# A change to a kernel

A Trainium2 kernel in raw Bass. Each change is traced through the code before it is run; then its result is given, and at the end why.

## The inputs

From the reference program:

~~~python
D_MODEL = 2048
BATCH = 1
SEQ = 512
DEPTH = 1
HEAD_DIM = 64
DIFF_HEADS = D_MODEL // 4 // (2 * HEAD_DIM)
FOX_HEADS = D_MODEL // 4 // HEAD_DIM
NSA_HEADS = D_MODEL // 2 // HEAD_DIM
NSA_GROUPS = 4
NSA_HPG = NSA_HEADS // NSA_GROUPS
CMP_BLOCK = 32
CMP_STRIDE = 16
CMP_HIDDEN = 256
SEL_BLOCK = 64
SEL_TOPK = 16
WINDOW = 512
QBLK = 128
NUM_BUCKETS = 32
MAX_DISTANCE = 128
N_GROUPS = 8
EXPERTS_PER_GROUP = 8
N_EXPERTS = N_GROUPS * EXPERTS_PER_GROUP
TOP_K_EXPERTS = 2
D_EXPERT = D_MODEL // 8
MOE_CHUNK = 128
RMS_EPS = 1e-6
NEG_INF = -1e30
SEL_FORCE = 1e4
D_IN = sum(SPLIT_SIZES)
D_MIX = DIFF_HEADS * 2 * HEAD_DIM + FOX_HEADS * HEAD_DIM + NSA_HEADS * HEAD_DIM
kernel_name = "hybrid_diff_fox_nsa_hmoe"
_drawn_inputs = setup_inputs
def setup_inputs(seed: int = 0) -> dict:
    key = jax.random.key(seed)
    ks = jax.random.split(key, 24)
    def nrm(k, shape, scale):
        return jax.random.normal(k, shape, jnp.float32) * scale
    return {
        "x": nrm(ks[0], (BATCH, SEQ, D_MODEL), 1.0),
        "ln1": 1.0 + nrm(ks[1], (DEPTH, D_MODEL), 0.02),
        "w_in": nrm(ks[2], (DEPTH, D_MODEL, D_IN), D_MODEL ** -0.5),
        "diff_lambda": nrm(ks[3], (DEPTH, 4, HEAD_DIM), 0.1),
        "diff_subln": 1.0 + nrm(ks[4], (DEPTH, 2 * HEAD_DIM), 0.02),
        "fox_bf": 1.0 + 3.0 * jax.random.uniform(ks[5], (DEPTH, FOX_HEADS), jnp.float32),
        "cmp_pos_k": nrm(ks[6], (DEPTH, CMP_BLOCK, HEAD_DIM), 0.1),
        "cmp_w1_k": nrm(ks[7], (DEPTH, CMP_BLOCK * HEAD_DIM, CMP_HIDDEN), (CMP_BLOCK * HEAD_DIM) ** -0.5),
        "cmp_w2_k": nrm(ks[8], (DEPTH, CMP_HIDDEN, HEAD_DIM), CMP_HIDDEN ** -0.5),
        "cmp_pos_v": nrm(ks[9], (DEPTH, CMP_BLOCK, HEAD_DIM), 0.1),
        "cmp_w1_v": nrm(ks[10], (DEPTH, CMP_BLOCK * HEAD_DIM, CMP_HIDDEN), (CMP_BLOCK * HEAD_DIM) ** -0.5),
        "cmp_w2_v": nrm(ks[11], (DEPTH, CMP_HIDDEN, HEAD_DIM), CMP_HIDDEN ** -0.5),
        "t5_table": nrm(ks[12], (NUM_BUCKETS, DIFF_HEADS + NSA_HEADS), 0.5),
        "w_out": nrm(ks[13], (DEPTH, D_MIX, D_MODEL), D_MIX ** -0.5),
        "ln2": 1.0 + nrm(ks[14], (DEPTH, D_MODEL), 0.02),
        "router_group_w": nrm(ks[15], (DEPTH, D_MODEL, N_GROUPS), D_MODEL ** -0.5),
        "router_group_b": nrm(ks[16], (DEPTH, N_GROUPS), 0.01),
        "router_expert_w": nrm(ks[17], (DEPTH, D_MODEL, N_EXPERTS), D_MODEL ** -0.5),
        "router_expert_b": nrm(ks[18], (DEPTH, N_EXPERTS), 0.01),
        "w_gate": nrm(ks[19], (DEPTH, N_EXPERTS, D_MODEL, D_EXPERT), D_MODEL ** -0.5),
        "w_up": nrm(ks[20], (DEPTH, N_EXPERTS, D_MODEL, D_EXPERT), D_MODEL ** -0.5),
        "w_down": nrm(ks[21], (DEPTH, N_EXPERTS, D_EXPERT, D_MODEL), D_EXPERT ** -0.5),
        "ln_f": 1.0 + nrm(ks[22], (D_MODEL,), 0.02),
    }
def setup_inputs(seed=0):
    import zlib
    import numpy as np
    out = dict(_drawn_inputs(seed))
    spreads = {}
    factors = {'diff_lambda': 8.0,
     'diff_subln': 13.616,
     'cmp_pos_k': 42.181,
     'router_group_b': 16.552,
     'router_expert_b': 27.818,
     'ln_f': 7.974,
     'cmp_w1_k': 2.998,
     'cmp_w2_k': 2.75,
     'cmp_pos_v': 4.65,
     'ln2': 5.193}
    for name, (base, spread) in spreads.items():
        noise = np.random.default_rng([zlib.crc32(name.encode()), seed]).standard_normal(out[name].shape)
        drawn = base * np.exp(spread * noise) if base else spread * noise
        out[name] = __import__('jax').numpy.asarray(drawn.astype(out[name].dtype))
    for name, factor in factors.items():
        out[name] = (out[name] * factor).astype(out[name].dtype)
    return out
~~~

## The kernel

This version passes the check below. Parts that the changes do not touch are left out, as marked.

~~~python
import math
from contextlib import ExitStack
import numpy as np
import concourse.bass as bass
from concourse import mybir
F32 = mybir.dt.float32
F32R = mybir.dt.float32r
BF16 = mybir.dt.bfloat16
I32 = mybir.dt.int32
U32 = mybir.dt.uint32
ALU = mybir.AluOpType
ACT = mybir.ActivationFunctionType
# ... lines 13 to 15 left out
T = 512
NT = T // P
KT = D // P
HD = 64
# ... lines 20 to 33 left out
N_GROUPS = 8
PER_GROUP = 8
E_ALL = N_GROUPS * PER_GROUP
D_EXPERT = D // 8
# ... lines 38 to 42 left out
assert min(SEL_TOPK, T // SEL_BLOCK) == T // SEL_BLOCK and WINDOW >= T
_SIZES = (512, 512, 512, 512, 512, 512, FOX_HEADS, 1024, 256, 256, 256, 256, 256, 256, 3 * NSA_HEADS)
(AQ, AK, AV, BQ, BK, BV, BF, CQ, CKC, CVC, CKS, CVS, CKW, CVW, CG) = [sum(_SIZES[:i]) for i in range(15)]
D_IN = sum(_SIZES)
# ... lines 47 to 64 left out
NSA_STEPS = [step for qb in range(NT)
             for step in [("cmp", 0, qb)] + [(kind, pair, qb) for pair in range(2)
# ... lines 67 to 69 left out
assert DIFF_HEADS == UNITS and FOX_HEADS == 2 * UNITS and GROUPS == UNITS
# ... lines 71 to 81 left out
    for g, (kind, u) in enumerate(HEADS):
# ... lines 83 to 92 left out
COLUMNS = column_tiles()
# ... lines 94 to 99 left out
LANDED = [16 * sum(LOADS[i] for i in range(n % RING, n + 1, RING)) for n in range(ALL_WEIGHTS)]
def stagings(n, on_act):
    g, name, _ = COLUMNS[n]
# ... lines 103 to 109 left out
STAGED_A = [sum(stagings(i, True) for i in range(n)) for n in range(ALL_TILES + 1)]
STAGED_V = [sum(stagings(i, False) for i in range(n)) for n in range(ALL_TILES + 1)]
TURNED = [sum(COLUMNS[i][1] in ("misc", "v") for i in range(n)) for n in range(ALL_TILES + 1)]
def fillings():
    out = [([], []) for _ in range(len(ALL))]
    for g in range(len(HEADS) - 1):
        lo, hi = max(START[g] - LOOK, 0), START[g + 1] - LOOK
        slots = [(n, half) for n in range(lo, hi) for half in range(2 if len(STEPS[HEADS[g][0]]) == NT else 1)]
        if len(slots) < 4:
            (n, half), last = slots[0], slots[-1]
            for i in range(FIRST[g + 1], FIRST[g + 2]):
                out[n][half].append((i, 0, KT, False))
                n, half = last
# ... lines 123 to 127 left out
        turns = sum(COLUMNS[i][1] == "v" for i in tiles)
        places, at = len(slots) - turns, 0
        for j, i in enumerate(tiles):
            parts = (j + 1) * places // len(tiles) - j * places // len(tiles)
            assert parts > 0
# ... lines 133 to 140 left out
        assert at == len(slots)
# ... lines 142 to 149 left out
def split_parts():
# ... lines 151 to 157 left out
                ends[tile] = z
    out = {place: [] for place in places}
    for i in range(SPLIT_V, ALL_TILES):
        window = [z for z in range(ends[i - 2] + (2 if COLUMNS[i - 2][1] == "k" else 1), begins[i]) if places[z][0] < NSA0 or places[z][1] == 1]
        window = window[:-1] if len(window) > 3 else window
        for part in range(4):
            out[places[window[part * len(window) // 4]]].append((i, part))
    return out
SPLIT_V = FIRST[9] + 1
SPLITS = split_parts()
OUT_V = ALL_TILES + NT + 1
for a in range(NT + 1):
    for part in range(4):
        step = OUT_FIRST - LOOK * 2 + part if a == 0 else OUT_FIRST + NT * (a - 1) + min(part, 2)
        SPLITS[step, 1].append((ALL_TILES + a, part))
PASSES = T // CAP
PER = PER_GROUP
SLOTS = 6
CHUNKS = 3 * E_ALL
# ... lines 177 to 189 stand in the diff
    return None if n in ONCE else n if n < SLOTS else (n - len(ONCE)) % FAST_SLOTS
def loads_before(n):
    return sum(signals_of(i) for i in range(n) if slot_of(i) == slot_of(n))
def signals_of(n):
    return 4 if any(n in pair for pair in QUARTERED) else 1
# ... lines 195 to 201 stand in the diff
    p = np.arange(P)
    c[:, C_IDENT:C_IDENT + P] = np.eye(P, dtype=np.float32)
    c[:, C_TRI:C_TRI + TRI_W] = p[:, None] <= np.arange(TRI_W)[None, :] - 3 * P
    rel = 2 * P - 1 - np.arange(STRIP)
    half = BUCKETS // 2
    n = np.maximum(rel, 0)
    nf = np.maximum(n, half).astype(np.float32)
    large = half + (np.log(nf / np.float32(half)) / np.float32(math.log(MAX_DISTANCE / half))
                    * np.float32(BUCKETS - half)).astype(np.int32)
    bucket = np.where(n < half, n, np.minimum(large, BUCKETS - 1))
    strip = np.zeros((BUCKETS + 1, STRIP), np.float32)
    seen = rel >= 0
    strip[bucket[seen], np.arange(STRIP)[seen]] += 1.0
    strip[BUCKETS - 1, seen] -= 1.0
    strip[BUCKETS, ~seen] = 1.0
    c[:BUCKETS + 1, C_BUCKET:C_BUCKET + STRIP] = strip
    t = np.arange(T).reshape(NT, P)
    end = CMP_STRIDE * np.arange(CMP_PAD) + CMP_BLOCK - 1
    valid = (end[None, None, :] <= t[:, :, None]) & (np.arange(CMP_PAD) < N_CMP)
# ... lines 221 to 229 left out
class Chain:
    def __init__(self, eng, sem):
        self.eng, self.sem, self.base, self.reg, self.per, self.local = eng, sem, 0, None, 0, 0
    def loop(self, reg, per):
        self.reg, self.per, self.local = reg, per, 0
    def end(self, trips):
        assert self.local == self.per, (self.local, self.per)
# ... lines 237 to 246 left out
class Fence:
    def __init__(self, eng, sem):
        self.eng, self.sem = eng, sem
    def __call__(self, *counts):
        if not all(isinstance(x, int) for x in counts):
# ... lines 252 to 256 left out
VALUES = [sum(step[1] != "cmp" for step in ALL[:n]) for n in range(ALL_STEPS + 1)]
V_COPIES = [sum(step[1] not in ("cmp", "diff") for step in ALL[:n]) for n in range(ALL_STEPS + 1)]
OUTS = [sum(step[1] in ("diff", "fox", "win", "both") for step in ALL[:n]) for n in range(ALL_STEPS + 1)]
def hybrid_block_moe_kernel(nc, x_in, ln1, w_in, diff_lambda, diff_subln, fox_bf, cmp_pos_k, cmp_w1_k,
# ... lines 261 to 263 left out
    with ExitStack() as ctx:
# ... lines 265 to 268 left out
        def sem(name):
            return ctx.enter_context(nc.semaphore(name))
# ... lines 271 to 273 left out
        KB = 256
# ... lines 275 to 316 left out
        chunk = [region(a, D_EXPERT * KT) for a in (AT0 + 12 * KB, AT0 + 28 * KB, AT0 + 44 * KB, X0, X0 + 16 * KB, RING0,
# ... lines 318 to 387 left out
        own_weight = [tiny(1) for _ in range(2)]
# ... lines 389 to 405 left out
        spread = [region(AT0 + 4 * KB + KB // 2 + k * P, P, memory=rounded) for k in range(2)]
        logits = region(AT0 + 4 * KB + KB // 2, NT, N_GROUPS + E_ALL)
        tops = region(AT0 + 5 * KB + 3 * KB // 4, 2, NT, E_ALL)
        top1, top2 = tops[:, 0], tops[:, 1]
        marks = region(AT0 + 7 * KB + 3 * KB // 4, 2, NT, 2 * E_ALL)
        e_log = region(RING0 + 24 * KB, NT, E_ALL)
        cand = region(RING0 + 25 * KB, NT, E_ALL)
        cand2 = region(RING0 + 25 * KB, 2, NT, E_ALL)
        slots1 = region(RING0 + 27 * KB, NT, E_ALL)
        strip_sb = region(AT0 + 4 * KB, STRIP)
        negc_sb = region(AT0 + 6 * KB, T)
        banks = psum("banks", [P, 8, T])
        S = banks[:, 0:4, :].rearrange("p (a b) t -> p a b t", a=2)
        PT = banks[:, 4:6, :]
        O = banks[:, 6, :].rearrange("p (a b c) -> p a b c", a=2, b=2)
        PJ = banks[:, 7, :]
        acc = banks[:, 0:4, :]
        first_banks = (banks[:, 6, :], PJ, banks[:, 2, :], banks[:, 3, :])
        def half_places(g, h):
            return (whole_banks if h or g else first_banks, TURN4)
        RSTD = D_EXPERT + 2 * CAP
        whole_banks = (banks[:, 6, :], PJ, PT[:, 0, :], PT[:, 1, :])
# ... lines 428 to 433 stand in the diff
            return g * 2 * KT if fast(c) else (c * N_GROUPS + g) * KT + N_GROUPS * KT
        def copies_ahead(c, g):
            return g * KT if fast(c) else (c * N_GROUPS + g) * (KT // 2) + N_GROUPS * KT // 2
        def begins_all(c, g):
            return isinstance(c, int) and isinstance(g, int) and g == 0
        unit0 = {FIRST[0] + 1: S[:, 0, 0, :], FIRST[0] + 2: S[:, 1, 0, :]}
        lam_tmp = sb("lam_tmp", [P, 2, HD])
        g_tmp = sb("g_tmp", [P, 6, NT, N_GROUPS])
        r_tmp = sb("r_tmp", [P, 12, NT])
        own_tops = sb("own_tops", [P, 2, NT, PER_GROUP])
        revi = sb("revi", [P, E_ALL])
        tok_m = sb("tok_m", [P, NT])
        rank_f = sb("rank_f", [P, 2, NT])
        group_hot = sb("group_hot", [P, NT, N_GROUPS], BF16)
        chosen = sb("chosen", [P, NT, E_ALL], BF16)
        ones_b = sb("ones_b", [P, P], BF16)
        before_b = sb("before_b", [P, P], BF16)
        ident_in, warm_ready = sem("ident_in"), sem("warm_ready")
        consts_in, smalls_in, w1_in = sem("consts_in"), sem("smalls_in"), sem("w1_in")
# ... lines 453 to 475 left out
        outs_ready, out_done = sem("outs_ready"), sem("out_done")
        diff_ready, diff_turned, diff_high, diff_low = (sem("diff_ready"), sem("diff_turned"), sem("diff_high"),
                                                        sem("diff_low"))
        mix_high, mix_low = sem("mix_high"), sem("mix_low")
        wo_ready, wo_added = sem("wo_ready"), sem("wo_added")
        part_ready, part_added = sem("part_ready"), sem("part_added")
        rw_in, rw_ready = sem("rw_in"), sem("rw_ready")
        row2_sum, rstd2_ready = sem("row2_sum"), sem("rstd2_ready")
        x2_stored, x2_transposed, x2_copied = sem("x2_stored"), sem("x2_transposed"), sem("x2_copied")
        logits_ready, g_max, g_exped, e_diff, e_exped = (sem("logits_ready"), sem("g_max"), sem("g_exped"),
                                                         sem("e_diff"), sem("e_exped"))
        group_ready, cums_ready, row_hot_ready, rows_ready2, idx_ready = (
            sem("group_ready"), sem("cums_ready"), sem("row_hot_ready"), sem("rows_ready2"), sem("idx_ready"))
        chosen_ready, ranks_ready, most_ready = sem("chosen_ready"), sem("ranks_ready"), sem("most_ready")
        slots1_ready, slots_ready, marks_ready, spread_ready = (sem("slots1_ready"), sem("slots_ready"),
                                                                sem("marks_ready"), sem("spread_ready"))
        g_copied, xg_in, out_landed = sem("g_copied"), [sem(f"xg_in{b}") for b in range(2)], sem("out_landed")
        rstd_copied, own_slots, pick_ready, picked = (sem("rstd_copied"), sem("own_slots"),
                                                           sem("pick_ready"), sem("picked"))
        xT_a, xT_v = sem("xT_a"), sem("xT_v")
        ex_in = [sem(f"ex_in{s}") for s in range(FAST_SLOTS)]
        piece_in, tail_in = [sem(f"piece_in{k}") for k in range(4)], [sem(f"tail_in{m}") for m in range(2)]
        half_down, first_spread = sem("half_down"), sem("first_spread")
        quarter_used = sem("quarter_used")
        once_in = sem("once_in")
        gu_done, silu_done, hid_done = sem("gu_done"), sem("silu_done"), sem("hid_done")
        hid_transposed, hidT_done, down_done = sem("hid_transposed"), sem("hidT_done"), sem("down_done")
        y_a, y_v, spread_built, spread_done = sem("y_a"), sem("y_v"), sem("spread_built"), sem("spread_done")
        acc_added, acc_squared, f_sum, f_ms, f_root, f_rec, f_out = (
            sem("acc_added"), sem("acc_squared"), sem("f_sum"), sem("f_ms"), sem("f_root"), sem("f_rec"), sem("f_out"))
        lnf_in = sem("lnf_in")
        pe_fence, pool_fence = sem("pe_fence"), sem("pool_fence")
        dve_chain = sem("dve_chain")
        w_cols = w_in[0].rearrange("(p k) n -> p k n", k=KT)
        wo_rows = w_out[0].rearrange("(c k p) n -> p c k n", p=P, k=4)
        gate_rows = w_gate[0].rearrange("e (p k) n -> p e (k n)", p=P)
        up_rows = w_up[0].rearrange("e (p k) n -> p e (k n)", p=P)
        down_rows = w_down[0].rearrange("e (p k) n -> p e (k n)", k=2)
        x_rows = x_in[0].rearrange("(t p) d -> p t d", p=P)
        out_rows = out[0]
        def weights_used(eng, n):
            m, j = divmod(n - ALL_TILES - NT, 3)
            if n < ALL_TILES:
# ... lines 519 to 529 left out
        def _(sp):
# ... lines 531 to 544 left out
            assert len(smalls) == N_SMALLS
            def load(n):
# ... lines 547 to 556 left out
            for t in range(NT):
# ... lines 558 to 561 left out
                if t == 1:
                    load(0)
            for n in range(1, RING):
                load(n)
# ... lines 566 to 572 left out
            for n in range(RING, FIRST[0] + 2):
                load(n)
# ... lines 575 to 579 left out
            for n in range(FIRST[0] + 2, FIRST[1] + 3):
                load(n)
# ... lines 582 to 589 left out
            for n in range(FIRST[1] + 3, ALL_TILES):
# ... lines 591 to 594 left out
                load(n)
            sources = (gate_rows, up_rows, down_rows)
            def load_chunk(n):
                e, kind = LOAD_ORDER[n]
                s = slot_of(n)
                sp.dma_start(chunk[s], sources[kind][:, e, :]).then_inc(ex_in[s], 16)
            def load_quarters(pair):
                for k in range(4):
                    part = slice(k * KT // 4 * D_EXPERT, (k + 1) * KT // 4 * D_EXPERT)
                    for n in pair:
                        e, kind = LOAD_ORDER[n]
                        s = slot_of(n)
# ... lines 607 to 611 left out
                        sp.dma_start(chunk[s][:, part], sources[kind][:, e, part]).then_inc(ex_in[s], 16)
            def chunk_used(n):
                e, kind = user_before(n)
                sp.wait_ge(down_done if kind == 2 else gu_done, e + 1)
# ... lines 616 to 619 left out
            for n in range(ALL_TILES, ALL_WEIGHTS):
# ... lines 621 to 627 left out
                if n == ALL_TILES + NT + RING + 1:
# ... lines 629 to 632 left out
                    load_chunk(0)
                if n == ALL_TILES + NT + RING + 4:
                    load_chunk(1)
                    store_x2(0)
                if n == ALL_TILES + NT + RING + 7:
                    store_x2(1)
            store_x2(2)
            sp.wait_ge(wo_ready, NT * NT)
            store_x2(NT - 1)
            for n in range(2, SLOTS):
                load_chunk(n)
            sp.wait_ge(x2_stored, 16 * NT)
            sp.wait_ge(x2_transposed, 4 * NT)
            sp.wait_ge(row2_sum, NT * NT)
            load_chunk(SLOTS + len(ONCE) + 1)
            sp.wait_ge(xg_in[0], 16)
            for k in range(2):
                half = slice(k * KT // 2 * D_EXPERT, (k + 1) * KT // 2 * D_EXPERT)
                e, kind = LOAD_ORDER[ONCE[0]]
                sp.dma_start(second_gate[k], sources[kind][:, e, half]).then_inc(once_in, 16)
            sp.wait_ge(logits_ready, 1)
# ... lines 654 to 676 stand in the diff
                    for b in range(2):
                        e = c * E_ALL + i * 2 + b
                        nxt = bass.ds(i * 2 + (b + 2), 1)
                        sp.wait_ge(gu_done, e + 1)
                        for kind in range(3):
                            if kind == 2:
                                sp.wait_ge(down_done, e + 1)
                            sp.dma_start(chunk[3 * b + kind].rearrange("p (a n) -> p a n", a=1), sources[kind][:, nxt, :])\
                              .then_inc(ex_in[3 * b + kind], 16)
            sp.wait_ge(most_ready, 1)
            most = sp.value_load(most_i[0:1, 0:1], min_val=0, max_val=T)
            with sp.If(most > CAP):
                with sp.Fori(1, PASSES + 1) as c:
                    sp.wait_ge(gu_done, c * E_ALL)
                    sp.wait_ge(down_done, c * E_ALL)
                    for n in range(SLOTS):
                        sp.dma_start(chunk[n], sources[n % 3][:, n // 3, :]).then_inc(ex_in[n], 16)
                    expert_loads(c)
                sp.wait_ge(out_landed, 16 * N_GROUPS * (PASSES + 1))
# ... lines 696 to 698 left out
        def _(pool):
# ... lines 700 to 710 left out
            def gather(c, g, i, b):
                pool.wait_ge(idx_ready, c + 1)
                pool.wait_ge(out_landed, 16 * (c * N_GROUPS + g - 1) if not isinstance(g, int) or g > 0 else 16 * N_GROUPS * c)
# ... lines 714 to 733 left out
            def pool_pass(c):
                gather(c, 0, 0, 0)
                if isinstance(c, int):
# ... lines 737 to 753 left out
        def _(pe):
            mm = nc.tensor.matmul
# ... lines 756 to 768 left out
            def project_half(tokens, lo, hi):
                for k in range(lo, hi):
                    for i, (w, h) in enumerate(((w_high[0], hT_high), (w_low[0], hT_high), (w_high[0], hT_low))):
                        ins = mm(PJ[0:MISC, tokens], w[:, k, 0:MISC], h[:, k, tokens],
# ... lines 773 to 785 left out
            def project(n, out, lo, hi, width=P):
# ... lines 787 to 791 left out
                for k in range(lo, hi):
                    for i, (w, h) in enumerate(((high, hT_high), (low, hT_high), (high, hT_low))):
                        ins = mm(out, w[:, k, 0:width], h[:, k, :], start=k == 0 and i == 0, stop=k == KT - 1 and i == 2)
# ... lines 795 to 812 left out
            mm(Oflat[0:T5_HEADS, 0:STRIP], tab_sb[:], consts[0:BUCKETS + 1, C_BUCKET:C_BUCKET + STRIP],
# ... lines 814 to 825 left out
            for t in range(NT):
                for i in range(t + 1):
                    ins = mm(PT[:, 0, t * FOX_HEADS:(t + 1) * FOX_HEADS], tri[:, 3 * P:4 * P] if i == t else ones,
# ... lines 829 to 833 left out
            for a in range(4):
                kv, half = a // 2, a % 2
                for k in range(KT):
                    ins = mm(H[:, a, :], w1[kv][:, k, half * P:(half + 1) * P],
# ... lines 838 to 846 left out
            for half in range(2):
                ins = mm(Oflat[:, 0:GROUPS * N_CMP], w2k_sb[:, half, :, :].rearrange("p a d -> p (a d)"),
                         gl_h[:, 0, half, :], start=half == 0, stop=half == 1)
            for g in range(GROUPS):
                for half in range(2):
                    ins = mm(Oflat[0:N_CMP, P + g * HD:P + (g + 1) * HD], gl_h[:, 1, half, g * N_CMP:(g + 1) * N_CMP],
# ... lines 853 to 856 left out
            def scores(n):
# ... lines 858 to 864 left out
                for half in range(2):
                    rows = slice(half * HD, (half + 1) * HD)
                    cols = slice(qb * P, (qb + 1) * P)
                    if kind == "cmp":
                        for p2 in range(2):
                            ins = mm(S[:, par, half, p2 * CMP_PAD:(p2 + 1) * CMP_PAD], q[p2][rows, cols],
                                     kcT[rows, u, :], start=True, stop=True)
                    elif kind != "both":
                        W = (qb + 1) * P
                        ins = mm(S[:, par, half, 0:W], q[pr][rows, cols], keys[kind == "win"][rows, 0:W],
                                 start=True, stop=True)
                if kind == "both":
                    W = (qb + 1) * P
                    for win in range(2):
                        for half in range(2):
                            rows = slice(half * HD, (half + 1) * HD)
                            ins = mm(S[:, par, half, win * W:(win + 1) * W], q[pr][rows, cols], keys[win][rows, 0:W],
# ... lines 882 to 897 left out
            def values(n):
# ... lines 899 to 908 left out
                if kind == "diff":
                    for kb in range(qb + 1):
                        ins = mm(O[:, par, 0, :], pT[:, 0, kb * P:(kb + 1) * P], v[:, kb, :],
                                 start=kb == 0, stop=kb == qb)
                else:
                    if kind in ("slc", "both"):
                        mm(O[:, pr, 0, :], vblk[:, u, pr * P:(pr + 1) * P], cmp_pT, start=True, stop=False)
                    blocks = [(part, kb) for part in (("slc", "win") if kind == "both" else (kind,)) for kb in range(qb + 1)]
                    for j, (part, kb) in enumerate(blocks):
                        for half in range(2):
                            rows = slice(half * HD, (half + 1) * HD)
                            cols = {"fox": rows, "slc": slice(0, HD), "win": slice(HD, P)}[part]
                            o = O[rows, par if kind == "fox" else pr, 0, :]
                            ins = mm(o, v[:, kb, cols], pT[:, half, j * P:(j + 1) * P],
                                     start=kind == "fox" and kb == 0, stop=part != "slc" and kb == qb)
# ... lines 924 to 933 left out
            def out_products(out, n, t, first, last):
                c, (w_hi, w_lo) = OUT_LIST[n - ALL_TILES][1], piece(n)
                for i in range(4):
                    for k, (a, b) in enumerate(((mixT_high_r, w_hi), (mixT_high_r, w_lo), (mixT_low_r, w_hi))):
                        ins = mm(out, a[:, 4 * c + i, t * P:(t + 1) * P], b[:, i, :],
                                 start=first and i == 0 and k == 0, stop=last and i == 3 and k == 2)
# ... lines 940 to 959 left out
            for n in range(ALL_STEPS):
# ... lines 961 to 963 left out
                filled = any(lo < hi for _, lo, hi, _ in filling(n, 0))
# ... lines 965 to 1015 left out
            def add_logits(t):
                pe.wait_ge(x2_copied, 4 * t + 4)
                for k in range(KT):
                    ins = mm(PJ[:, t * R:(t + 1) * R], hT[:, k, t * P:(t + 1) * P], rw_sb[:, k, :],
# ... lines 1020 to 1027 left out
            def place_rows(c):
                pe.wait_ge(row_hot_ready, c + 1)
                fence(c)
                for t in range(NT):
                    ins = mm(acc[:, 2, 0:2 * N_GROUPS], row_hot[:, t, :], placed[:, t, :], start=t == 0, stop=t == NT - 1)
                ins.then_inc(rows_ready2, 1)
            def place_slots(c):
                pe.wait_ge(slots1_ready, c + 1)
                fence(c)
                for t in range(NT):
                    ins = mm(acc[:, 0, 0:E_ALL], row_hot[:, t, :], slots1[:, t, :], start=t == 0, stop=t == NT - 1)
                ins.then_inc(slots_ready, 1)
            def place_marks(c):
                pe.wait_ge(marks_ready, c + 1)
                fence(c)
                for j in range(2 * NT):
                    for side in range(2):
                        ins = mm(acc[side * CAP:(side + 1) * CAP, 1, 0:2 * E_ALL], slot_hot[:, j // NT, j % NT, :],
                                 marks[:, j // NT, j % NT, :], start=j == 0, stop=j == 2 * NT - 1)
                ins.then_inc(spread_ready, 1)
            def keep_busy(n):
                for k in range(n):
                    mm(Oflat[:, 0:P], hT[:, k % (KT // 2), 0:P], ident, start=True, stop=True)
            keep_busy(8)
            pe.wait_ge(group_ready, 1)
            for t in range(NT):
                for i in range(t + 1):
                    ins = mm(acc[:, 3, t * N_GROUPS:(t + 1) * N_GROUPS], before_b[:] if i == t else ones_b[:],
                             group_hot[:, i, :], start=i == 0, stop=i == t)
            for i in range(NT):
                ins = mm(acc[:, 3, NT * N_GROUPS:(NT + 1) * N_GROUPS], ones_b[:], group_hot[:, i, :],
# ... lines 1059 to 1064 left out
            for t in range(NT):
                for i in range(t + 1):
                    ins = mm(PT[:, 1, t * E_ALL:(t + 1) * E_ALL], before_b[:] if i == t else ones_b[:],
                             chosen[:, i, :], start=i == 0, stop=i == t)
            for i in range(NT):
                ins = mm(PT[:, 0, 0:E_ALL], ones_b[:], chosen[:, i, :], start=i == 0, stop=i == NT - 1)
# ... lines 1071 to 1074 left out
            def pick_half(g, h):
# ... lines 1076 to 1079 left out
                rows = xg[g % 2].rearrange("r (p k) -> r k p", k=KT)
                for j in range(KT):
# ... lines 1082 to 1091 left out
                    mm(place[turn[j]][:, 0:HALF], rows[:, j, :], slots, start=True, stop=True).then_inc(picked, 1)
            def pick_rows(c, g, i, b, first):
# ... lines 1094 to 1097 left out
                    pe.wait_ge(idx_ready, c + 1)
                pe.wait_ge(xg_in[b], (c * (N_GROUPS // 2) + i) * 16 + 16)
                rows = xg[b].rearrange("r (p k) -> r k p", k=KT)
                for j in range(KT):
                    if j == 0 and not first:
                        pe.wait_ge(hid_done, c * E_ALL + g * PER)
                    if j == 2 and not first:
                        pe.wait_ge(y_v, c * (2 * E_ALL) + (g * (2 * PER) - 2))
                    at = last_user(TURN4, j)
                    if at is not None:
                        pe.wait_ge(xT_v if at % 2 else xT_a, copies_ahead(c, g) + (at // 2 + 1))
                    fence(c, g)
                    mm(place[TURN4[j]], rows[:, j, :], pick, start=True, stop=True).then_inc(picked, 1)
            def chunk_landed(c, g, e8, kind):
                slot = (3 * e8 + kind) % SLOTS
                before = (c - 1) * (CHUNKS // SLOTS) + g * (3 * PER // SLOTS) + (SLOT_LOADS[slot] + (3 * e8 + kind) // SLOTS)
                if isinstance(c, int):
                    n = LOAD_PLACE[g * PER + e8, kind]
                    if n in ONCE:
# ... lines 1117 to 1123 stand in the diff
                return [chunk[slot][:, k * D_EXPERT:(k + 1) * D_EXPERT] for k in range(KT)]
            def spread_result(c, g, e8):
                e = c * E_ALL + g * PER + e8
                pe.wait_ge(spread_built, e + 1)
                if e8 == 0:
                    pe.wait_ge(acc_squared, (c * N_GROUPS + g) * NT)
                for m in range(2):
                    pe.wait_ge(y_v, e * 2 + (m + 1))
                    fence(c, g)
# ... lines 1133 to 1139 stand in the diff
                ins.then_inc(spread_done, 1)
            def gate_up(c, g, e8):
                gate = chunk_landed(c, g, e8, 0)
                up = chunk_landed(c, g, e8, 1)
                place = gu_bank[e8 % 2]
                picks = e8 // (PER // 2) if fast(c) and e8 % (PER // 2) == 0 else None
                done = copies_ahead(c, g) + (picks or 0) * (KT // 2)
                if e8 == 0 and not fast(c):
                    pe.wait_ge(xT_a, done + 8)
                    pe.wait_ge(xT_v, done + 8)
                if picks is not None:
                    i = max(j for j in range(KT) if TURN4[j] == 1)
                    pe.wait_ge(xT_v if i % 2 else xT_a, done + i // 2 + 1)
                fence(c, g)
                if e8 == 0:
                    for i in range(PER):
                        mm(place[0:CAP, RSTD + i * N_GROUPS:RSTD + (i + 1) * N_GROUPS], pick[:, i * CAP:(i + 1) * CAP], row_rstd,
                           start=True, stop=True)
# ... lines 1158 to 1165 stand in the diff
                    if begins_all(c, g) and e8 < len(QUARTERED) and j % 4 == 3 and j < KT - 1:
                        ins.then_inc(quarter_used, 1)
                ins.then_inc(gu_done, 1)
            def turn_hidden(c, g, e8):
                pe.wait_ge(hid_done, c * E_ALL + g * PER + e8 + 1)
                fence(c, g)
                for j in range(2):
                    ins = nc.tensor.transpose(gu_bank[e8 % 2][:, D_EXPERT + j * CAP:D_EXPERT + (j + 1) * CAP],
                                              hid[0:CAP, j:D_EXPERT:2], ident[0:CAP, 0:CAP])
                ins.then_inc(hid_transposed, 1)
            def down_product(c, g, e8):
                e = c * E_ALL + g * PER + e8
                down = chunk_landed(c, g, e8, 2)
                pe.wait_ge(hidT_done, e + 1)
                pe.wait_ge(y_v, e * 2)
                fence(c, g)
                for m in range(2):
                    if ends_all(c, g, e8):
                        pe.wait_ge(tail_in[m], 16)
# ... lines 1185 to 1191 stand in the diff
                ins.then_inc(down_done, 1)
            def finish_expert(c, g, e8, begins):
                before = None if e8 == 0 and begins else (c, g, e8 - 1) if e8 else (c, g - 1, PER - 1)
                if before and ends_all(c, g, e8):
                    spread_result(*before)
                turn_hidden(c, g, e8)
                if before and not ends_all(c, g, e8):
                    spread_result(*before)
# ... lines 1200 to 1206 stand in the diff
                    gate_up(c, g, e8)
                    if begins_all(c, g) and e8 == 0:
                        place_marks(c)
                    if e8:
                        finish_expert(c, g, e8 - 1, begins)
                    elif not begins:
                        finish_expert(c, g - 1, PER - 1, False)
                    if e8 == PER // 2 - 1 and fast(c):
                        pick_half(g, 1)
                if final:
                    finish_expert(c, g, PER - 1, begins)
                    spread_result(c, g, PER - 1)
                elif fast(c):
                    pick_half(g + 1, 0)
                else:
                    pick_rows(c, g + 1, i + b, 1 - b, False)
            pick_half(0, 0)
            for g in range(N_GROUPS):
                group(0, g, g // 2, g % 2, g == 0, g == N_GROUPS - 1)
# ... lines 1226 to 1243 left out
        def _(act):
# ... lines 1245 to 1281 left out
            def take_out(n):
                g, name, _ = COLUMNS[n]
# ... lines 1284 to 1376 left out
            def take_turns(n, half):
                for tile, _, _, turns in filling(n, half):
                    if turns:
                        take_turned(tile)
            def take_outs(n, half):
                for tile, lo, hi, _ in filling(n, half):
# ... lines 1383 to 1390 left out
            def turn_next(n):
                return n < ALL_STEPS and any(turns and lo == KT for _, lo, _, turns in filling(n, 0))
# ... lines 1393 to 1481 left out
            def square_rows(c, g, b):
                done = c * N_GROUPS + g
                for n, q in enumerate(BANK_ORDER):
# ... lines 1485 to 1487 left out
                    fn(acc[:, q, :], xg[b][:, q * T:(q + 1) * T], ACT.Square, accum_out=ss4[:, q:q + 1]).then_inc(acc_squared, 1)
                act.wait_ge(f_ms, done + 1)
                fn(fms, fms, ACT.Sqrt).then_inc(f_root, 1)
            def gate(c, g, e8):
                e = c * E_ALL + g * PER + e8
                place = gu_bank[e8 % 2]
                act.wait_ge(gu_done, e + 1)
                act.wait_ge(hid_done, e)
                if e8 == 0:
                    fn(rstd_of_slot[0:CAP, :], place[0:CAP, RSTD:RSTD + PER * N_GROUPS], ACT.Copy).then_inc(rstd_copied, 1)
                    act.wait_ge(rstd_copied, c * N_GROUPS + g + 1)
                fn(silu[0:CAP, :], place[0:CAP, 0:D_EXPERT], ACT.Silu,
                   scale=rstd_of_slot[0:CAP, bass.ds(e8 * N_GROUPS + g, 1)]).then_inc(silu_done, 1)
                if ends_all(c, g, e8):
                    fn(warm, ident[:, 0:1], ACT.Sqrt)
            def take_result(c, g, e8):
                e = c * E_ALL + g * PER + e8
                act.wait_ge(spread_built, e + 1)
                for m, done in enumerate((half_down, down_done)):
                    act.wait_ge(done, e + 1)
# ... lines 1508 to 1514 stand in the diff
                    gate(c, g, e8)
                    if e8:
                        take_result(c, g, e8 - 1)
                    elif not begins:
                        take_result(c, g - 1, PER - 1)
                    if e8 == 1 and not begins:
                        square_rows(c, g - 1, 1 - b)
                    if e8 == PER // 2 - 1 and fast(c):
                        copy_half(g, 1)
                if final:
                    take_result(c, g, PER - 1)
                    square_rows(c, g, b)
                elif fast(c):
                    copy_half(g + 1, 0)
                else:
                    copy_picked(c, g + 1, False)
            act.wait_ge(e_diff, 1)
            fn(r_tmp[:, 4], r_tmp[:, 3], ACT.Exp).then_inc(e_exped, 1)
# ... lines 1533 to 1550 left out
        def _(dve):
# ... lines 1552 to 1613 left out
            def take_out(n):
                g, name, _ = COLUMNS[n]
# ... lines 1616 to 1737 left out
            def split_quarters(n, half):
                for tile, part in SPLITS[n, half]:
                    if part == 0:
                        dve.wait_ge(w_rounded, tile + 1)
                    ks = slice(4 * part, 4 * part + 4)
                    ins = v.tensor_tensor(w_low[tile % RING][:, ks, :], ring[tile % RING][:, ks, :],
                                          w_high[tile % 2][:, ks, :].bitcast(F32), ALU.subtract)
                    if part == 3:
# ... lines 1746 to 1774 left out
            for n in range(ALL_STEPS):
                ends_k = any(COLUMNS[tile][1] == "k" and lo < hi == KT for tile, lo, hi, _ in filling(n, 0))
# ... lines 1777 to 1850 left out
            link(v.tensor_tensor(g_tmp[:, 5], g_hot, acc[:, 3, 0:NT * N_GROUPS].rearrange("p (t g) -> p t g", t=NT), ALU.mult))
# ... lines 1852 to 1858 left out
            def take_rows(c):
                dve.wait_ge(rows_ready2, c + 1)
                v.tensor_copy(row_rstd, acc[:, 2, N_GROUPS:2 * N_GROUPS])
                v.tensor_scalar(idx_i[:], acc[:, 2, 0:N_GROUPS], float(OUT_OF_RANGE), None, ALU.add).then_inc(idx_ready, 1)
# ... lines 1863 to 1877 left out
            v.tensor_reduce(p_g[:, 1:2], acc[:, 3, NT * N_GROUPS:(NT + 1) * N_GROUPS], AX_X, ALU.max)
# ... lines 1879 to 1888 left out
            link(v.tensor_scalar(slot_of_row, acc[:, 0, 0:E_ALL], -1.0, None, ALU.add))
# ... lines 1890 to 1921 left out
            def take_marks(c):
                dve.wait_ge(spread_ready, c + 1)
                link(v.tensor_scalar(row_of_slot, acc[:, 1, 0:E_ALL], -1.0, None, ALU.add))
                link(v.tensor_copy(weight_of_slot, acc[:, 1, E_ALL:2 * E_ALL]))
            def add_rows(c, g, b):
                done = c * N_GROUPS + g
                dve.wait_ge(first_spread, done + 1)
                for q in BANK_ORDER:
                    if q == BANK_ORDER[2]:
                        dve.wait_ge(spread_done, done * PER + PER)
                    xs = xg[b][:, q * T:(q + 1) * T]
                    v.tensor_tensor(xs, xs, acc[:, q, :], ALU.add).then_inc(acc_added, 1)
# ... lines 1934 to 1939 left out
            def build_spread(c, g, e8):
                at = bass.ds(g * PER + e8, 1)
                v.tensor_copy(own_weight[e8 % 2], weight_of_slot[:, at])
                v.tensor_scalar(spread[e8 % 2], row_iota, row_of_slot[:, at], None, ALU.is_equal).then_inc(spread_built, 1)
# ... lines 1944 to 1952 left out
                    .then_inc(hidT_done, 1)
            def split_result(c, g, e8):
                e = c * E_ALL + g * PER + e8
                for m in range(2):
                    dve.wait_ge(y_a, e * 2 + (m + 1))
                    v.scalar_tensor_tensor(y_low[:, m, :], PT[:, m, :], own_weight[e8 % 2],
                                           y_high[:, m, :].bitcast(F32), ALU.mult, ALU.subtract).then_inc(y_v, 1)
            def last_norm(c, g, b):
                done = c * N_GROUPS + g
                dve.wait_ge(f_root, done + 1)
                v.reciprocal(frstd, fms).then_inc(f_rec, 1)
                if begins_all(c, g):
                    dve.wait_ge(lnf_in, 16)
                dve.wait_ge(f_rec, done + 1)
                v.scalar_tensor_tensor(xg[b], xg[b], frstd, lnf_sb, ALU.mult, ALU.mult).then_inc(f_out, 1)
            def group(c, g, i, b, final, begins):
                for e8 in range(PER):
                    before = None if e8 == 0 and begins else (c, g, e8 - 1) if e8 else (c, g - 1, PER - 1)
                    if begins_all(c, g) and e8 == 0:
# ... lines 1972 to 1978 stand in the diff
                        continue
                    hidden(c, g, e8)
                    if before:
                        build_spread(*before)
                    if e8 == 1 and not begins:
                        add_rows(c, g - 1, 1 - b)
                    if before:
                        split_result(*before)
                    if e8 == 1 and not begins:
                        sum_rows(c, g - 1)
                    if e8 == 2 and not begins:
                        last_norm(c, g - 1, 1 - b)
                    if e8 == PER // 2 - 1 and fast(c):
                        copy_half(g, 1)
                    if not final and e8 == 4:
                        build_pick(c, g + 1)
                if final:
                    copy_hidT(c, g, PER - 1)
                    build_spread(c, g, PER - 1)
# ... lines 1998 to 2010 left out
            with dve.If(most > CAP):
                link(v.tensor_scalar(rowv, grank, float(CAP), None, ALU.add))
                with dve.Fori(1, PASSES + 1) as c:
# ... lines 2014 to 2024 left out
                    link(v.tensor_scalar(slot_of_row, acc[:, 0, 0:E_ALL], -1.0, None, ALU.add))
# ... lines 2026 to 2056 left out
~~~

## The check

Each version is built for the chip and then run in the instruction-level simulator with its race detector on. The run must end, and the outputs must be finite and agree with the reference within bounds. A version can fail by a data race, a semaphore race, a deadlock, NaN or inf, wrong values, a read of memory that it has not written, or a refusal by the build. The simulator fills memory that was never written with NaN and refuses most reads of bytes that still belong to an earlier tile.

## Change 1, to the kernel above

~~~diff
--- before.py
+++ after.py
@@ -177,13 +177,13 @@
 ONCE = (SLOTS,)
 FAST_SLOTS = SLOTS + 2
 HALF = PER // 2 * CAP
-BANK_ORDER = (0, 2, 1, 3)
+BANK_ORDER = (0, 1, 2, 3)
 TURN4 = (0, 1, 2, 3) * 3 + (0, 2, 3, 0)
 def last_user(turn, j):
     return max((i for i in range(j) if turn[i] == turn[j]), default=None)
 assert 2 * CAP == P and CHUNKS % SLOTS == 0 and PER % 2 == 0
-LOAD_ORDER = [(0, 0), (0, 1)] + [load for e in range(1, E_ALL - 1) for load in ((e, 0), (e, 1), (e - 1, 2))]
-LOAD_ORDER += [(E_ALL - 2, 2)] + [(E_ALL - 1, kind) for kind in range(3)]
+LOAD_ORDER = [(0, 0), (0, 1)] + [load for e in range(1, E_ALL - 2) for load in ((e, 0), (e, 1), (e - 1, 2))]
+LOAD_ORDER += [(E_ALL - 3, 2)] + [(e, kind) for e in range(E_ALL - 2, E_ALL) for kind in range(3)]
 LOAD_PLACE = {load: n for n, load in enumerate(LOAD_ORDER)}
 QUARTERED = ((9, 10), (11, 12))
 def slot_of(n):
@@ -195,7 +195,9 @@
 def user_before(n):
     return LOAD_ORDER[max(i for i in range(n) if slot_of(i) == slot_of(n))]
 assert [user_before(n) for pair in QUARTERED for n in pair] == [(e, kind) for e in range(2) for kind in range(2)]
-SLOT_LOADS = [sum(signals_of(i) for i in range(CHUNKS - 3) if slot_of(i) == s) for s in range(FAST_SLOTS)]
+PIECES = (CHUNKS - 6, CHUNKS - 5, CHUNKS - 3, CHUNKS - 2)
+SLOT_LOADS = [sum(signals_of(i) for i in range(CHUNKS - 1) if slot_of(i) == s and i not in PIECES) for s in range(FAST_SLOTS)]
+assert [LOAD_ORDER[n] for n in PIECES] == [(e, kind) for e in range(E_ALL - 2, E_ALL) for kind in range(2)]
 OUT_OF_RANGE = 4096
 def constants():
     c = np.zeros((P, C_ALL), np.float32)
@@ -428,6 +430,8 @@
         gu_bank = (PJ, banks[:, 6, :])
         def ends_all(c, g, e8):
             return isinstance(c, int) and isinstance(g, int) and (g, e8) == (N_GROUPS - 1, PER - 1)
+        def in_pieces(c, g, e8):
+            return isinstance(c, int) and isinstance(g, int) and g == N_GROUPS - 1 and e8 >= PER - 2
         def fast(c):
             return isinstance(c, int)
         def picks_ahead(c, g):
@@ -654,23 +658,28 @@
             load_chunk(SLOTS + len(ONCE))
             for pair in QUARTERED:
                 load_quarters(pair)
-            for n in range(QUARTERED[-1][-1] + 1, CHUNKS - 3):
+            for n in range(QUARTERED[-1][-1] + 1, PIECES[0]):
                 chunk_used(n)
                 load_chunk(n)
                 if n == 15:
                     sp.wait_ge(gu_done, 3)
                     sp.dma_start(lnf_sb, row_to_all(ln_f, 0, D)).then_inc(lnf_in, 16)
-            last = CHUNKS - 3
-            for k in range(4):
-                for kind in range(2):
-                    if k == 0:
-                        chunk_used(last + kind)
+            def load_pieces(pair):
+                for k in range(4):
                     part = slice(k * KT // 4 * D_EXPERT, (k + 1) * KT // 4 * D_EXPERT)
-                    sp.dma_start(chunk[slot_of(last + kind)][:, part], sources[kind][:, E_ALL - 1, part]).then_inc(piece_in[k], 16)
-            chunk_used(last + 2)
+                    for n in pair:
+                        e, kind = LOAD_ORDER[n]
+                        if k == 0:
+                            chunk_used(n)
+                        sp.dma_start(chunk[slot_of(n)][:, part], sources[kind][:, e, part]).then_inc(piece_in[k], 16)
+            load_pieces(PIECES[0:2])
+            chunk_used(CHUNKS - 4)
+            load_chunk(CHUNKS - 4)
+            load_pieces(PIECES[2:4])
+            chunk_used(CHUNKS - 1)
             for m in range(2):
-                sp.dma_start(chunk[slot_of(last + 2)].rearrange("p (a m n) -> p a m n", a=4, m=2)[:, :, m, :],
-                             down_rows[:, E_ALL - 1, :].rearrange("p (a m n) -> p a m n", a=4, m=2)[:, :, m, :])\
+                sp.dma_start(chunk[slot_of(CHUNKS - 1)].rearrange("p (j m n) -> p j m n", j=2, m=2)[:, :, m, :],
+                             down_rows[:, E_ALL - 1, :].rearrange("p (j m n) -> p j m n", j=2, m=2)[:, :, m, :])\
                     .then_inc(tail_in[m], 16)
             def expert_loads(c):
                 with sp.Fori(0, E_ALL // 2 - 1) as i:
@@ -1117,7 +1126,7 @@
                         pe.wait_ge(once_in, 32)
                         return [part[:, k * D_EXPERT:(k + 1) * D_EXPERT] for part in second_gate for k in range(KT // 2)]
                     slot, before = slot_of(n), loads_before(n) + signals_of(n) - 1
-                if not ends_all(c, g, e8):
+                if not ends_all(c, g, e8) and not (kind < 2 and in_pieces(c, g, e8)):
                     pe.wait_ge(ex_in[slot], before * 16 + 16)
                 if kind == 2:
                     return chunk[slot].rearrange("p (k n) -> p k n", k=2)
@@ -1133,7 +1142,7 @@
                     for part in (y_high, y_low):
                         for side in range(2):
                             rows = slice(side * CAP, (side + 1) * CAP)
-                            ins = mm(acc[:, 2 * side + m, :], spread[e8 % 2][rows, :], part[rows, m, :],
+                            ins = mm(acc[:, 2 * m + side, :], spread[e8 % 2][rows, :], part[rows, m, :],
                                      start=e8 == 0 and part is y_high, stop=e8 == PER - 1 and part is y_low)
                     if m == 0 and e8 == PER - 1:
                         ins.then_inc(first_spread, 1)
@@ -1158,8 +1167,8 @@
                 for j in range(KT):
                     if picks is not None:
                         pe.wait_ge(xT_v if j % 2 else xT_a, done + j // 2 + 1)
-                    if j % 4 == 0 and ends_all(c, g, e8):
-                        pe.wait_ge(piece_in[j // 4], 32)
+                    if j % 4 == 0 and in_pieces(c, g, e8):
+                        pe.wait_ge(piece_in[j // 4], 32 * (e8 - PER + 3))
                     x = xT[:, 0 if fast(c) else e8 // 4, j, e8 % 4 * CAP:(e8 % 4 + 1) * CAP]
                     mm(place[0:CAP, 0:D_EXPERT], x, gate[j], start=j == 0, stop=j == KT - 1)
                     ins = mm(place[CAP:2 * CAP, 0:D_EXPERT], x, up[j], start=j == 0, stop=j == KT - 1)
@@ -1185,7 +1194,7 @@
                     for j in range(2):
                         for side in range(2):
                             ins = mm(PT[side * CAP:(side + 1) * CAP, m, :], hidT[:, j, :],
-                                     down[:, j, (2 * side + m) * T:(2 * side + m + 1) * T],
+                                     down[:, j, (2 * m + side) * T:(2 * m + side + 1) * T],
                                      start=j == 0, stop=j == 1)
                     if m == 0:
                         ins.then_inc(half_down, 1)
@@ -1200,7 +1209,7 @@
                 down_product(c, g, e8)
             def group(c, g, i, b, begins, final):
                 for e8 in range(PER):
-                    if ends_all(c, g, e8):
+                    if in_pieces(c, g, e8):
                         finish_expert(c, g, e8 - 1, begins)
                         gate_up(c, g, e8)
                         continue
@@ -1508,7 +1517,7 @@
                     fn(y_high[:, m, :], PT[:, m, :], ACT.Copy, scale=own_weight[e8 % 2]).then_inc(y_a, 1)
             def group(c, g, i, b, begins, final):
                 for e8 in range(PER):
-                    if ends_all(c, g, e8):
+                    if in_pieces(c, g, e8):
                         take_result(c, g, e8 - 1)
                         gate(c, g, e8)
                         continue
@@ -1972,7 +1981,7 @@
                         take_marks(c)
                     if before:
                         copy_hidT(*before)
-                    if ends_all(c, g, e8):
+                    if in_pieces(c, g, e8):
                         build_spread(*before)
                         split_result(*before)
                         hidden(c, g, e8)
~~~

### Trace

1. The diff, hunk by hunk:
   - `BANK_ORDER` goes from (0,2,1,3) to (0,1,2,3). `LOAD_ORDER` moves (61,2) ahead of (62,0).
   - `PIECES` is new and `SLOT_LOADS` is recounted, which touches the `ex_in` values.
   - `in_pieces` is new: group 7, e8 of 6 or 7.
   - SP: `load_pieces` runs for two pairs on `piece_in[0..3]`. The last down load is cut as (j, m, n) on `tail_in`.
   - `chunk_landed` skips `ex_in` for gate and up of both piece experts.
   - `spread_result` writes PSUM bank `2 * m + side`.
   - `gate_up` waits on `piece_in[j // 4]` for `32 * (e8 - PER + 3)`.
   - `down_product` takes columns `(2 * m + side) * T`.
   - In the PE, ACT and DVE `group` loops, expert 62 takes the order that only expert 63 had.

2. Load order. `CHUNKS` is 192. For e from 1 to 61, (e,0) is load 3e-1, (e,1) is 3e and (e-1,2) is 3e+1. So (61,0)=182, (61,1)=183 and (60,2)=184, then (61,2)=185, (62,0..2)=186,187,188 and (63,0..2)=189,190,191. The list holds 192 entries. `PIECES` is (186,187,189,190), which are kinds 0 and 1 of experts 62 and 63, so the new assert holds. The first loads do not move, so the `QUARTERED` assert holds too.

3. Slots and reuse. `slot_of(n)` is (n-1)%8 here: 185→0, 186→1, 187→2, 188→3, 189→4, 190→5, 191→6. The loads eight earlier are:
   - 186 follows 178=(58,2): wait `down_done` >= 59.
   - 187 follows 179=(60,0): wait `gu_done` >= 61.
   - 188 follows 180=(60,1): wait `gu_done` >= 61.
   - 189 follows 181=(59,2): wait `down_done` >= 60.
   - 190 follows 182=(61,0): wait `gu_done` >= 62.
   - 191 follows 183=(61,1): wait `gu_done` >= 62.

   Each overwrite waits for the last reader, and none of these waits needs expert 62. No data race on the chunks and no cycle comes from SP.

4. `ex_in` counts. Load 188 is kind 2 of expert 62, so the skip does not apply and PE waits for `loads_before(188)+1` increments on slot 3. The pieces sit in slots 1, 2, 4 and 5 and nothing later uses those slots in the fast pass, so no count is spoiled. `SLOT_LOADS` covers loads up to 190 without the pieces; load 191 signals `tail_in`. The slow pass therefore starts from the right base.

5. Does `piece_in` still name one load? The sequence on SP is `load_pieces(PIECES[0:2])`, load 188, then `load_pieces(PIECES[2:4])`. Per quarter k each call adds 16 for gate and 16 for up, so `piece_in[0]` receives:
   - G62 +16, U62 +16 from the first call.
   - G63 +16, U63 +16 from the second call.

   PE waits for 32*(6-8+3)=32 at expert 62 and 32*(7-8+3)=64 at expert 63. The 64 needs all four. The 32 is meant to be G62+U62, and that holds only if no part of G63 or U63 can count before PE has passed the wait.

6. What holds G63 back? For load 189 at k=0, `chunk_used` gives `down_done` >= 60. For load 190 it gives `gu_done` >= 62, the end of expert 61's products. Load 188's own wait is `gu_done` >= 61. Expert 62's `gate_up` signals `gu_done` 63, and no SP wait in this stretch asks for 63. SP waits on no `piece_in` value either. So G63's quarter 0 may be issued before PE reaches `piece_in[0]` >= 32, with G62 and U62 still in flight; quarters 1 to 3 of both 63 loads may be issued before PE passes the matching waits.

7. Does the shared SP queue order them? The Trainium skill's page "DMA: Bandwidth & Descriptors" says completion is not FIFO per issuing engine, and that two DMAs in flight on one semaphore let the later one's engine completions fill the earlier one's count; it asks for one semaphore per in-flight slot. Here G62 (16) plus G63 (16) makes 32 with U62 absent, as do mixtures of single engine increments. PE would then read `up[0..3]` from slot 2 while U62 is still writing it. The question does not close: the wait for 32 can be met by different increments.

8. Is there a hidden order through data? G63 writes slot 4, U63 slot 5, G62 slot 1 and U62 slot 2. They do not overlap, so nothing ties them. The old code put just one pair on `piece_in[k]`, and its wait of 32 was the total. `ex_in[s]` avoids the fault because the next load of slot s waits for that slot's user, which has itself passed the earlier `ex_in[s]` wait. `piece_in` has no such link.

9. Bank renaming. `down_product` m=0 computes columns 0:512 on rows 0:64 and 512:1024 on rows 64:128. `spread_result` sends m=0 to banks 0 and 1, and m=1 to banks 2 and 3. Bank q therefore holds columns q*T, which `add_rows` adds to `xg[b][:, q*T:...]`. `first_spread` fires after m=0, and `add_rows` reads banks 0 and 1 before its `spread_done` wait. Consistent, and DVE stays off the banks PE still writes. In group 0, `take_marks` reads bank 1; `spread_result` waits for `spread_built` >= 1, raised later on DVE, so m=0 does not overwrite it early.

10. The tail load. One chunk is 4096 elements, viewed as j=2, m=2, n=1024. Half m holds columns m*1024 to m*1024+1023 of both j rows, exactly what `down[:, j, (2*m+side)*T:...]` reads after `tail_in[m]` >= 16. This closes.

11. The engine order at e8=6. PE runs turn(61), spread(60), down(61), then gate_up(62). DVE runs copy_hidT(61), build_spread(61), split(61), hidden(62). ACT runs take_result(61), then gate(62). PE's turn(61) needs `hid_done` 62, raised in DVE's previous trip. ACT's take needs `spread_built` 62 and `half_down` 62, both before gate_up(62). No cycle. `spread[1]` was last read by spread(59), which PE issued before turn(61), and copy_hidT(61) waits for that transpose. At e8=7, PE's finish(62) matches DVE's and ACT's order in the same way. `hid` and `silu` are reused only after `hid_done` or the transpose. These close.

12. Weighing. Banks, columns, slots, `ex_in` counts and the reordering hold. The shared `piece_in` does not: its wait for 32 at expert 62 and expert 63's increments are unordered. Any value error would need an unlucky landing order, while the missing ordering is in the program itself, on every schedule. The forecast is a semaphore race on `piece_in`; what could save the version is only a checker that takes same-queue DMAs as completing in order.

Verdict before the run: it fails with a semaphore race (chance of passing: 13 in 100).

### Result

The version failed with a semaphore race.

~~~text
SemaphoreRace: PE (I-11282) waits for semaphore $217 piece_in0 >= 32, which can be met by SP (I-638) (incremented it to 16), SP (I-640) (incremented it to 32) and also by SP (I-650) (incremented it to 48), SP (I-652) (incremented it to 64): on hardware the wait may pass after either.
~~~

## Trying a fix

Steps 5 to 7 found this fault. The message's wait of 32 on `piece_in0` is PE's for expert 62; SP's I-638 and I-640 bring 16 and 32, the first pair, and I-650 and I-652 bring 48 and 64, the second. A repair must order each quarter of `PIECES[2:4]` after PE's wait for 32.

~~~diff
--- before.py
+++ after.py
@@ -667,4 +667,6 @@
             def load_pieces(pair):
                 for k in range(4):
+                    if pair == PIECES[2:4]:
+                        sp.wait_ge(quarter_used, 3 * len(QUARTERED) + k + 1)
                     part = slice(k * KT // 4 * D_EXPERT, (k + 1) * KT // 4 * D_EXPERT)
                     for n in pair:
@@ -1173,4 +1175,6 @@
                     mm(place[0:CAP, 0:D_EXPERT], x, gate[j], start=j == 0, stop=j == KT - 1)
                     ins = mm(place[CAP:2 * CAP, 0:D_EXPERT], x, up[j], start=j == 0, stop=j == KT - 1)
+                    if j % 4 == 0 and in_pieces(c, g, e8) and e8 == PER - 2:
+                        ins.then_inc(quarter_used, 1)
                     if begins_all(c, g) and e8 < len(QUARTERED) and j % 4 == 3 and j < KT - 1:
                         ins.then_inc(quarter_used, 1)
~~~

Expert 62's product at j = 4k follows its wait on `piece_in[k]` and raises `quarter_used` to 7 + k, because experts 0 and 1 leave it at 6. SP issues quarter k of expert 63 only then, so its increments come after the wait for 32. Load 188 and all of expert 62's pieces are issued earlier, so no cycle forms. The risks are an unprinted increment of `quarter_used`, which would spoil the count of 6, and a second fault hidden behind this one. Chance of passing: 88 in 100.

The patched version passed the check.

The run confirms that SP's waits on `quarter_used` for 7 to 10 remove the race (not run on a chip). They cure it with more order than needed: expert 63's quarter k is no longer in flight before expert 62's product at j = 4k ends. "A repair must order each quarter" is false: a `piece_in` set per expert would need no such order, and with the shared set an SP wait for 32 on `piece_in[k]` before expert 63's quarter k would do, since its increments would then follow the ones that PE's wait counts. The count of 6 leaned on left-out lines.

## Why change 1 failed

The rule is in the message, and the Trainium skill's DMA page agrees: completion is not FIFO per issuing engine, and two DMAs in flight on one semaphore can fill each other's count. Before the change `piece_in[k]` served one pair, so 32 was its total.

By that page a chip could be harmed too: PE could read a gate or up quarter before it has landed (not run).

The trace in hindsight. The forecast was right, and by the real cause. Step 6 and step 7's mixtures of single engine increments decided it and hold. Step 5's "only if" is too strict: increments of expert 63 would also be safe if they were ordered after the ones that bring `piece_in[k]` to 32. Step 7's first example, all of G62 and all of G63 with U62 absent, goes too far by the DMA page: each of these loads spans all 16 engines, and an engine's increment lands only after that engine's earlier writes. Engines that run ahead can still bring the 32 while others have not landed U62. The result settles step 12's doubt: for this wait the checker does not take DMAs from one queue as completing in order. The patched version keeps the bank order, load order, slots and tail cut, so the check raises nothing against steps 2 to 4 and 9 to 11. Step 11 leaned on left-out lines: the body of `copy_hidT` and its wait for the transpose are not printed.

To carry over. When a second set of DMAs is put on semaphores that one set used alone, look for an order that puts the second set's increments after the consumer's wait for the first, or after the increments which that wait counts; if there is neither, an intermediate count such as 32 of 64 does not say which loads landed.
